# A change to a kernel

A Trainium2 kernel in raw Bass. Each change is traced through the code before it is run; then its result is given, and at the end why.

## The inputs

From the reference program:

~~~python
D_MODEL = 1024
BATCH = 1
SEQ = 1024
DEPTH = 1
DEC_BATCH = 8
DEC_SEQ = 8
PAST_LEN = 2048
PAGE_SIZE = 128
HEAD_DIM = 64
MIX_WIDTH = D_MODEL
RET_HEADS = MIX_WIDTH // 2 // HEAD_DIM
SWA_HEADS = MIX_WIDTH // 2 // HEAD_DIM
SWA_KV_HEADS = 2
SWA_GROUP = SWA_HEADS // SWA_KV_HEADS
WINDOW = 128
SWA_BLOCK = WINDOW
RET_CHUNK = 128
D_FF = ((8 * D_MODEL // 3 + 127) // 128) * 128
RET_W = RET_HEADS * HEAD_DIM
SWA_W = SWA_HEADS * HEAD_DIM
KV_W = SWA_KV_HEADS * HEAD_DIM
IN_COLS = 4 * RET_W + SWA_W + 2 * KV_W
LN_EPS = 1e-5
GN_EPS = 1e-5
DN_ALPHA = (2.0 * DEPTH) ** 0.25
DN_BETA = (8.0 * DEPTH) ** -0.25
kernel_name = "hymba_retention_swa_sink_macaron_deepnorm_step"
_drawn_inputs = setup_inputs
def setup_inputs(seed: int = 0) -> dict:
    key = jax.random.key(seed)
    ks = jax.random.split(key, 18)
    n = lambda i, shape: jax.random.normal(ks[i], shape, jnp.float32)
    return {
        "x_prompt": n(0, (BATCH, SEQ, D_MODEL)),
        "x_sample": n(1, (DEC_BATCH, DEC_SEQ, D_MODEL)),
        "state_ret": 0.5 * n(2, (DEPTH, DEC_BATCH, RET_HEADS, HEAD_DIM, HEAD_DIM)),
        "cache_swa_k": n(3, (DEPTH, DEC_BATCH, WINDOW, SWA_KV_HEADS, HEAD_DIM)),
        "cache_swa_v": n(4, (DEPTH, DEC_BATCH, WINDOW, SWA_KV_HEADS, HEAD_DIM)),
        "ln_gain": 1.0 + 0.02 * n(5, (DEPTH, 3, D_MODEL)),
        "ln_bias": 0.02 * n(6, (DEPTH, 3, D_MODEL)),
        "w_in": n(7, (DEPTH, D_MODEL, IN_COLS)) * D_MODEL ** -0.5,
        "ret_gn_w": 1.0 + 0.02 * n(8, (DEPTH, RET_W)),
        "swa_sinks": 0.5 * n(9, (DEPTH, SWA_HEADS)),
        "w_out": n(10, (DEPTH, MIX_WIDTH, D_MODEL)) * (MIX_WIDTH ** -0.5 * DN_BETA),
        "ffn1_gate": n(11, (DEPTH, D_MODEL, D_FF)) * D_MODEL ** -0.5,
        "ffn1_up": n(12, (DEPTH, D_MODEL, D_FF)) * D_MODEL ** -0.5,
        "ffn1_down": n(13, (DEPTH, D_FF, D_MODEL)) * (D_FF ** -0.5 * DN_BETA),
        "ffn2_gate": n(14, (DEPTH, D_MODEL, D_FF)) * D_MODEL ** -0.5,
        "ffn2_up": n(15, (DEPTH, D_MODEL, D_FF)) * D_MODEL ** -0.5,
        "ffn2_down": n(16, (DEPTH, D_FF, D_MODEL)) * (D_FF ** -0.5 * DN_BETA),
    }
def setup_inputs(seed=0):
    import zlib
    import numpy as np
    out = dict(_drawn_inputs(seed))
    spreads = {}
    factors = {'ret_gn_w': 8.0, 'swa_sinks': 7.676}
    for name, (base, spread) in spreads.items():
        noise = np.random.default_rng([zlib.crc32(name.encode()), seed]).standard_normal(out[name].shape)
        drawn = base * np.exp(spread * noise) if base else spread * noise
        out[name] = __import__('jax').numpy.asarray(drawn.astype(out[name].dtype))
    for name, factor in factors.items():
        out[name] = (out[name] * factor).astype(out[name].dtype)
    return out
~~~

## The kernel

This version passes the check below. Parts that the changes do not touch are left out, as marked.

~~~python
from contextlib import ExitStack
import numpy as np
import concourse.bass as bass
from concourse import mybir
F32 = mybir.dt.float32
F32R = mybir.dt.float32r
ACT = mybir.ActivationFunctionType
ALU = mybir.AluOpType
AX = mybir.AxisListType
P = 128
D_MODEL = 1024
D_FF = 2816
KT = D_MODEL // P
FT = D_FF // P
SEQ = 1024
DEC_BATCH, DEC_SEQ = 8, 8
DEC = DEC_BATCH * DEC_SEQ
TOK = SEQ + DEC
HEADS, HD = 8, 64
PAIRS = HEADS // 2
# ... lines 21 to 23 left out
BLOCKS = SEQ // P
EPS = 1e-5
ALPHA = 2.0 ** 0.25
QSCALE = HD ** -0.5
MASKED = -1e30
CHUNKS = [(0, 362), (362, 726), (726, TOK)]
CW = max(b - a for a, b in CHUNKS)
RET, SWA = 0, 1
class Core:
    def __init__(self, nc, semaphore, banks):
        self.nc, self.semaphore, self.banks = nc, semaphore, banks
# ... lines 35 to 45 stand in the diff
    def __init__(self, nc, at):
        self.nc, self.at = nc, at
    def put(self, name, shape, dtype=F32):
        t = self.nc.alloc_sbuf_tensor_at(name, shape, dtype, offset=self.at)
        self.at += -(-int(np.prod(shape[1:])) * 4 // 32) * 32
        return t
def three_passes(pe, out, weights, moving, first, last):
    (wh, wl), (xh, xl) = weights, moving
    pe.matmul(out, wh, xh, start=first, stop=False)
    pe.matmul(out, wh, xl, start=False, stop=False)
    return pe.matmul(out, wl, xh, start=False, stop=last)
def load_stage(core, x_in, small_in, small, ones_mean, ones_head, eps, acc, xh, xl):
    sem = lambda n: core.semaphore("load_" + n)
    x_loaded = [sem(f"x_loaded{c}") for c in range(len(CHUNKS))]
    small_loaded, hi_done, lo_done, scaled, filled = map(
        sem, ("small_loaded", "hi_done", "lo_done", "scaled", "filled"))
    def sync_x(sp, c):
        a, b = CHUNKS[c]
        sp.dma_start(acc[:, :, a:b], x_in[:, :, a:b]).then_inc(x_loaded[c], 16)
    def sync_small(sp):
        sp.dma_start(small[:, 0:SMALL_W], small_in).then_inc(small_loaded, 16)
        sp.wait_ge(small_loaded, 16)
    def gpsimd(pool):
        pool.memset(ones_mean[:, :], 1.0 / D_MODEL).then_inc(filled, 1)
        pool.memset(ones_head[:, :], 0.0).then_inc(filled, 1)
        pool.memset(eps[:, :], EPS).then_inc(filled, 1)
        pool.wait_ge(filled, 3)
        for h in range(2):
            d = slice(HD * h, HD * h + HD)
            pool.memset(ones_head[d, d], 1.0 / HD).then_inc(filled, 1)
        pool.wait_ge(filled, 5)
    def scalar(act, c):
        a, b = CHUNKS[c]
        act.wait_ge(x_loaded[c], 16)
        act.activation(xh[:, :, a:b], acc[:, :, a:b], ACT.Copy).then_inc(hi_done, 1)
    def vector(dve):
        for c, (a, b) in enumerate(CHUNKS):
            dve.wait_ge(hi_done, c + 1)
            dve.tensor_tensor(xl[:, :, a:b], acc[:, :, a:b], xh[:, :, a:b].bitcast(F32),
                              ALU.subtract).then_inc(lo_done, 1)
            dve.wait_ge(lo_done, c + 1)
            dve.tensor_scalar(acc[:, :, a:b], acc[:, :, a:b], 2 * ALPHA, None, ALU.mult).then_inc(scaled, 1)
    return Stage(sync_x=sync_x, sync_small=sync_small, gpsimd=gpsimd, scalar=scalar, vector=vector,
                 x_ready=lo_done, acc_ready=(scaled, len(CHUNKS)))
def ffn_stage(core, tag, at, stage_at, w_in, acc, xh, xl, x_ready, x_halves, acc_ready, norm, last_norm=None,
              room=None):
    m = Layout(core.nc, at)
    w_hi = [[m.put(f"{tag}w_hi{s}{j}", [P, KT, P], F32R) for j in range(3)] for s in range(2)]
    w_lo = [[m.put(f"{tag}w_lo{s}{j}", [P, KT, P], F32R) for j in range(3)] for s in range(2)]
# ... lines 95 to 98 left out
    stage = Layout(core.nc, stage_at).put(tag + "stage", [P, 3, D_MODEL])
    GATE, UP, DOWN = range(3)
    NC_ = len(CHUNKS)
    DOWNS = KT * NC_
    sem = lambda n: core.semaphore(tag + n)
    gate_ps, up_ps, down_ps = core.banks[0:2], core.banks[2:4], core.banks[4:8]
    staged = [sem(f"staged{j}") for j in range(3)]
    hi_done = sem("hi_done")
# ... lines 107 to 113 left out
    down_free = sem("down_free")
    A, B = FT - 2, FT - 1
# ... lines 116 to 129 left out
    def sync_early(sp):
        if room:
            sp.wait_ge(*room)
        for j in range(3):
            sp.dma_start(stage[:, j, :], w_in[0, :, j, :]).then_inc(staged[j], 16)
    def sync(sp):
        with sp.Fori(1, FT) as f:
            for j in (GATE, UP):
                sp.wait_ge(gu_split, 2 * f - 1 + j)
                sp.dma_start(stage[:, j, :], w_in[bass.ds(f, 1), :, j, :].rearrange("a p n -> (a p) n")).then_inc(staged[j], 16)
            sp.wait_ge(down_split, f)
            sp.dma_start(stage[:, DOWN, :], w_in[bass.ds(f, 1), :, DOWN, :].rearrange("a p n -> (a p) n")).then_inc(staged[DOWN], 16)
    def round_part(act, f, s, j):
        act.wait_ge(staged[j], 16 * f + 16)
        act.activation(w_hi[s][j][:, :, :].rearrange("p k n -> p (k n)"), stage[:, j, :],
                       ACT.Copy).then_inc(hi_done, 1)
# ... lines 146 to 148 left out
    def scalar(act):
# ... lines 150 to 154 left out
        def round_h(f, s, c):
            a, b = CHUNKS[c]
            act.wait_ge(pair_free, 2 + number(f, c) + 1)
            act.activation(h_hi[s][:, a:b], h_full[:, buffer_of(f, s, c), 0:b - a],
                           ACT.Copy).then_inc(h_hi_done, 1)
        def step(f, s):
            if not (isinstance(f, int) and f == 0):
                act.wait_ge(up_done, 3 * f)
            round_part(act, f + 1, 1 - s, GATE)
            round_part(act, f + 1, 1 - s, UP)
            silu_chunk(f, s, 0)
            silu_chunk(f, s, 1)
            round_h(f, s, 0)
            silu_chunk(f, s, 2)
            round_h(f, s, 1)
            round_h(f, s, 2)
            if not (isinstance(f, int) and f == 0):
                act.wait_ge(down_done, DOWNS * f)
            round_part(act, f + 1, 1 - s, DOWN)
# ... lines 174 to 178 left out
        act.wait_ge(up_done, 3 * A)
# ... lines 180 to 182 left out
        act.wait_ge(down_done, DOWNS * A)
# ... lines 184 to 194 left out
    def split(pool, f, s):
        for j, done in ((GATE, gu_split), (UP, gu_split), (DOWN, down_split)):
            pool.wait_ge(hi_done, 3 * f + j + 1)
            pool.tensor_tensor(w_lo[s][j][:, :, :].rearrange("p k n -> p (k n)"), stage[:, j, :],
                               w_hi[s][j][:, :, :].rearrange("p k n -> p (k n)").bitcast(F32),
                               ALU.subtract).then_inc(done, 1)
# ... lines 201 to 207 left out
    def tensor(pe):
        def gate_or_up(f, s, c, j):
            a, b = CHUNKS[c]
            ps, done = ((gate_ps, gate_done), (up_ps, up_done))[j]
# ... lines 212 to 216 left out
            mm.then_inc(done, 1)
        def gate_up(f, s, c, between=lambda: None):
            if isinstance(f, int) and f == 0:
                pe.wait_ge(x_ready, x_halves * (c + 1))
            pe.wait_ge(pair_free, number(f, c) + (2 if isinstance(f, int) and (f, c) == LAST[-1] else 1))
# ... lines 222 to 224 left out
        def down(f, s):
            pe.wait_ge(down_split, f + 1)
            n = 0
            for d in range(KT):
                for c, (a, b) in enumerate(CHUNKS):
                    if d == 0:
                        pe.wait_ge(h_lo_done, number(f, c) + 1)
                    pe.wait_ge(down_free, DOWNS * f + n + 1 + DOWNS - 4)
# ... lines 233 to 236 left out
        def last_downs(c):
            a, b = CHUNKS[c]
            pe.wait_ge(h_lo_done, max(number(A, c), number(B, c)) + 1)
            if c == 0:
                pe.wait_ge(down_split, FT)
            for d in range(KT):
                n = KT * c + d
                pe.wait_ge(down_free, DOWNS * (A + 1) + n + 1 - 4)
# ... lines 245 to 249 left out
        def step(f, s):
            for c in range(NC_):
                gate_up(f, s, c)
            down(f - 1, 1 - s)
# ... lines 254 to 267 left out
        gate_up(A, 0, 2, between=lambda: norm.mean(pe, 0))
# ... lines 269 to 273 left out
    def vector(dve):
# ... lines 275 to 298 left out
        def add_down(f):
            n = 0
            for d in range(KT):
                for a, b in CHUNKS:
                    dve.wait_ge(down_free, DOWNS * f + n + 1)
                    dve.wait_ge(down_done, DOWNS * f + n + 1)
                    dve.tensor_tensor(acc[:, d, a:b], down_ps[n % 4][:, 0:b - a], acc[:, d, a:b],
                                      ALU.add).then_inc(down_free, 1)
                    n += 1
        def add_last(c, ds=range(KT)):
            a, b = CHUNKS[c]
            for d in ds:
                n = KT * c + d
                dve.wait_ge(down_free, DOWNS * A + NC_ * d + c + 1)
                dve.wait_ge(down_done, DOWNS * A + n + 1)
                dve.tensor_tensor(acc[:, d, a:b], down_ps[n % 4][:, 0:b - a], acc[:, d, a:b],
                                  ALU.add).then_inc(down_free, 1)
        def final(c):
            return down_free, DOWNS * (A + 1) + KT * (c + 1)
        def step(f, s):
            h_tile(f, s)
            add_down(f - 1)
        h_tile(0, 0)
        dve.wait_ge(*acc_ready)
        dve.sem_inc(down_free, DOWNS)
        tiles(dve, step)
        h_and_split(A, 0, 0)
        add_down(A - 1)
        h_and_split(A, 0, 1)
# ... lines 328 to 330 left out
        norm.gather(dve, 0, final(0))
        norm.centre(dve, 0)
        h_and_split(A, 0, 2)
        add_last(1, range(4))
        norm.fold(dve, 0)
        add_last(1, range(4, KT))
        norm.normalise(dve, 0)
        h_and_split(B, 1, 2)
        norm.centre(dve, 1, (0,))
# ... lines 340 to 355 stand in the diff
        self.scale, self.acc, self.gain, self.bias, self.ones, self.eps = scale, acc, gain, bias, ones_mean, eps
        self.work, self.rstd, self.xh, self.xl = work, rstd, xh, xl
        self.rescale, self.y_out = rescale, y_out
        self.mean_ps, self.var_ps = banks
        sem = lambda n: core.semaphore(tag + n)
        self.gathered, self.mean_done, self.centred, self.squared, self.folded, self.var_done = map(
            sem, ("gathered", "mean_done", "centred", "squared", "folded", "var_done"))
        self.std_done, self.rstd_done, self.scaled, self.affine, self.hi_done, self.lo_done = map(
            sem, ("std_done", "rstd_done", "scaled", "affine", "hi_done", "lo_done"))
        self.rescaled, self.stored = sem("rescaled"), sem("stored")
        self.x_ready = self.lo_done
        self.acc_ready = (self.rescaled, len(CHUNKS))
    def half(self, h):
        return slice(KT // 2 * h, KT // 2 * h + KT // 2)
    def mean(self, pe, c):
        a, b = CHUNKS[c]
        pe.wait_ge(self.gathered, 3 * c + 3)
        pe.matmul(self.mean_ps[:, 0:b - a], self.ones[:, :], self.work[:, 0, a:b],
                  start=True, stop=True).then_inc(self.mean_done, 1)
    def variance(self, pe, c):
        a, b = CHUNKS[c]
        pe.wait_ge(self.folded, 3 * c + 3)
        if c:
            pe.wait_ge(self.std_done, c)
        pe.matmul(self.var_ps[:, 0:b - a], self.ones[:, :], self.work[:, 0, a:b],
                  start=True, stop=True).then_inc(self.var_done, 1)
    def add_tiles(self, dve, c, src, done):
        a, b = CHUNKS[c]
        dve.tensor_tensor(self.work[:, 0:4, a:b], src[:, 0:4, a:b], src[:, 4:8, a:b], ALU.add).then_inc(done, 1)
        for i, n in enumerate((2, 1)):
            dve.wait_ge(done, 3 * c + i + 1)
            dve.tensor_tensor(self.work[:, 0:n, a:b], self.work[:, 0:n, a:b], self.work[:, n:2 * n, a:b],
                              ALU.add).then_inc(done, 1)
    def gather(self, dve, c, acc_done):
        dve.wait_ge(*acc_done)
        if c:
            dve.wait_ge(self.centred, 2 * c)
        self.add_tiles(dve, c, self.acc, self.gathered)
# ... lines 394 to 401 left out
    def fold(self, dve, c):
        dve.wait_ge(self.squared, 2 * c + 2)
        self.add_tiles(dve, c, self.work, self.folded)
    def normalise(self, dve, c):
        a, b = CHUNKS[c]
        dve.wait_ge(self.std_done, c + 1)
        dve.reciprocal(self.rstd[:, a:b], self.rstd[:, a:b]).then_inc(self.rstd_done, 1)
        dve.wait_ge(self.rstd_done, c + 1)
        dve.wait_ge(self.centred, 2 * c + 2)
        for h in range(2):
            k = self.half(h)
            dve.scalar_tensor_tensor(self.acc[:, k, a:b], self.acc[:, k, a:b], self.scale,
                                     self.rstd[:, a:b].unsqueeze(1).to_broadcast([P, KT // 2, b - a]),
                                     ALU.mult, ALU.mult).then_inc(self.scaled, 1)
        for h in range(2):
            dve.wait_ge(self.scaled, 2 * c + h + 1)
            for k in range(KT // 2 * h, KT // 2 * h + KT // 2):
                i = dve.tensor_scalar(self.acc[:, k, a:b], self.acc[:, k, a:b], self.gain[:, k:k + 1],
                                      self.bias[:, k:k + 1], ALU.mult, ALU.add)
            i.then_inc(self.affine, 1)
    def low_part(self, eng, c):
        a, b = CHUNKS[c]
        for h in range(2):
            k = self.half(h)
            eng.wait_ge(self.hi_done, 2 * c + h + 1)
            if c:
                eng.wait_ge(self.lo_done, 2 * c)
            eng.tensor_tensor(self.xl[:, k, a:b], self.acc[:, k, a:b], self.xh[:, k, a:b].bitcast(F32),
                              ALU.subtract).then_inc(self.lo_done, 1)
    def finish(self, dve, c):
        a, b = CHUNKS[c]
        dve.wait_ge(self.lo_done, 2 * c + 2)
        dve.tensor_scalar(self.acc[:, :, a:b], self.acc[:, :, a:b], self.rescale, None,
                          ALU.mult).then_inc(self.rescaled, 1)
    def square(self, act, c):
        a, b = CHUNKS[c]
        for h in range(2):
            k = self.half(h)
            act.wait_ge(self.centred, 2 * c + h + 1)
            act.activation(self.work[:, k, a:b], self.acc[:, k, a:b], ACT.Square,
                           scale=self.scale).then_inc(self.squared, 1)
    def deviation(self, act, c):
        a, b = CHUNKS[c]
        act.wait_ge(self.var_done, c + 1)
        act.activation(self.rstd[:, a:b], self.var_ps[:, 0:b - a], ACT.Sqrt,
                       bias=self.eps[:, 0:1]).then_inc(self.std_done, 1)
    def round(self, act, c):
        a, b = CHUNKS[c]
        for h in range(2):
            act.wait_ge(self.affine, 2 * c + h + 1)
            k = self.half(h)
            act.activation(self.xh[:, k, a:b], self.acc[:, k, a:b], ACT.Copy).then_inc(self.hi_done, 1)
# ... lines 454 to 460 left out
def weight_buffers(m, tag):
    stage = m.put(tag + "stage", [P, 2, D_MODEL])
    w_hi = [m.put(f"{tag}w_hi{s}", [P, D_MODEL], F32R) for s in range(2)]
    w_lo = [m.put(f"{tag}w_lo{s}", [P, D_MODEL], F32R) for s in range(2)]
    return stage, w_hi, w_lo
def project_tile(pe, out, w_hi, w_lo, xh, xl, a, b):
    for k in range(KT):
        d = slice(P * k, P * k + P)
        mm = three_passes(pe, out[:, 0:b - a], (w_hi[:, d], w_lo[:, d]), (xh[:, k, a:b], xl[:, k, a:b]),
                          k == 0, k == KT - 1)
    return mm
TOKEN_TILES = BLOCKS + 1
TURN_BATCHES = [(0, 3), (3, 6), (6, 9)]
# ... lines 474 to 492 stand in the diff
    hi_done, lo_done = sem("hi_done"), sem("lo_done")
    proj_done = sem("proj_done")
    proj_free = sem("proj_free")
    turned = sem("turned")
    turn_free = sem("turn_free")
    k_copied = sem("k_copied")
    zeroed = sem("zeroed")
    def sync_early(sp):
        for s in range(2):
            sp.dma_start(stage[:, s, :], w_in[s]).then_inc(staged[s], 16)
    def sync(sp):
        with sp.Fori(1, TILES // 2) as i:
            for s in range(2):
                sp.wait_ge(lo_done, 2 * i + s - 1)
# ... lines 507 to 519 stand in the diff
            act.wait_ge(proj_done, 3 + 12 * t + n + 1)
            ps = proj_ps[n % 4][:, 0:b - a]
            if j == Q:
                out, func = q_t[:, bass.ds(t, 1), a:b].rearrange("p o n -> p (o n)"), ACT.Copy
            elif j == K:
                out, func = k_turn[:, a:b], ACT.Copy
            elif j == V:
                out, func = v_turn[:, a:b], ACT.Copy
            else:
                out, func = gate_t[:, bass.ds(t, 1), a:b].rearrange("p o n -> p (o n)"), ACT.Silu
            act.activation(out, ps, func).then_inc(proj_free, 1)
        def evacuate(t, j):
            if j == K:
                act.wait_ge(turned, 6 * t + 3)
                act.wait_ge(k_copied, 3 + 3 * t)
            if j == V:
# ... lines 536 to 595 stand in the diff
                    a, b = tile_tokens(u)
# ... lines 597 to 621 stand in the diff
        def step(t):
            for j in (K, V):
                for n, (u0, u1) in enumerate(TURN_BATCHES):
                    dve.wait_ge(turned, 6 + 6 * t + 3 * (j - K) + n + 1)
                    heads = bass.ds(t * P, P)
                    for u in range(u0, u1):
                        rows = P if u < BLOCKS else DEC
                        ps = turn_ps[n][0:rows, P * (u - u0):P * (u - u0) + P]
                        if j == V:
                            i = dve.tensor_copy(v_tok[0:rows, u, heads], ps)
                        else:
                            decay = (k_decay if u < BLOCKS else k_decay_dec)[0:rows, bass.ds(2 * t, 2)]
                            i = dve.tensor_tensor(
                                k_tok[0:rows, u, heads].rearrange("p (h n) -> p h n", h=2),
                                ps.rearrange("p (h n) -> p h n", h=2),
                                decay.unsqueeze(2).to_broadcast([rows, 2, HD]), ALU.mult)
                    i.then_inc(turn_free, 1)
        with dve.Fori(0, PAIRS) as t:
            step(t)
    return Stage(sync_early=sync_early, scalar_early=scalar_early, gpsimd_early=gpsimd_early,
                 scalar_second=scalar_second, gpsimd_second=gpsimd_second,
                 sync=sync, scalar=scalar, gpsimd=gpsimd, tensor=tensor, vector=vector)
def retention_stage(core, at, tables, g_chunk, g_dec, state_in, q_t, k_t, k_tok, v_tok, state_out,
                    state_dec_out):
    tag = "rt_"
    m = Layout(core.nc, at)
    mask = m.put(tag + "mask", [P, 2, PAIRS, P])
    q_decay = m.put(tag + "q_decay", [P, PAIRS, P])
    mask_dec = m.put(tag + "mask_dec", [P, 2, PAIRS, DEC])
    q_decay_dec = m.put(tag + "q_decay_dec", [P, PAIRS, DEC])
    own = m.put(tag + "own", [P, DEC_BATCH])
# ... lines 653 to 657 left out
    LAST = BLOCKS
    sem = lambda n: core.semaphore(tag + n)
    score_ps, out_ps, kv_ps = [core.banks[0:2], core.banks[2:4]], core.banks[4:6], core.banks[6:8]
    tables_in, dec_in = sem("tables_in"), sem("dec_in")
    scored, masked, q_ready, kv_done, state_done, out_done, out_read, owned, stored, dec_state_done, \
        zeroed = map(sem, ("scored", "masked", "q_ready", "kv_done", "state_done", "out_done",
# ... lines 664 to 669 left out
    def sync(sp):
# ... lines 671 to 675 left out
        sp.wait_ge(state_done, PAIRS * BLOCKS)
        sp.dma_start(state_out, state[(BLOCKS - 1) % 2][:, :, :]).then_inc(stored, 16)
# ... lines 678 to 696 left out
    def tensor(pe):
# ... lines 698 to 715 left out
        def output(n):
            a, b, w = tokens(n)
            pe.wait_ge(masked, 2 * n + 2)
            if n == LAST:
                pe.wait_ge(zeroed, 1)
# ... lines 721 to 749 left out
        for t in range(PAIRS):
            if t < 2:
                pe.wait_ge(state_done, PAIRS * BLOCKS)
# ... lines 753 to 759 left out
    def vector(dve):
        dve.wait_ge(tables_in, 80)
        for n in range(LAST + 1):
            a, b, w = tokens(n)
            if n == LAST:
                dve.wait_ge(out_done, n - 1)
                dve.memset(probs[n % 2][DEC:P, :, :], 0.0).then_inc(zeroed, 1)
# ... lines 767 to 787 left out
        for t in range(PAIRS):
            dve.wait_ge(kv_done, BLOCKS + t + 1)
# ... lines 790 to 792 left out
    def scalar(act):
        for n in range(LAST + 1):
# ... lines 795 to 797 left out
            for h in range(2):
                d = slice(HD * h, HD * h + HD)
                act.activation(q_t[d, :, a:b], out_ps[h][d, 0:w * PAIRS].rearrange("p (t i) -> p t i", i=w),
                               ACT.Copy).then_inc(out_read, 1)
    return Stage(sync=sync, gpsimd=gpsimd, tensor=tensor, vector=vector, scalar=scalar)
def group_norm_stage(core, at, gn_sum, gn_spread, ones_head, eps, gn_w, o_t, gate_t, mix_hi, mix_lo):
# ... lines 804 to 809 left out
    sem = lambda n: core.semaphore(tag + n)
    mean_ps, var_ps, spread_ps = core.banks[0:2], core.banks[2:4], core.banks[4:8]
    tables_in, mean_done, centred, squared, var_done, std_done, rstd_done, spread_done, scaled, \
        gated, hi_done, lo_done = map(sem, (
            "tables_in", "mean_done", "centred", "squared", "var_done", "std_done", "rstd_done",
            "spread_done", "scaled", "gated", "hi_done", "lo_done"))
    N = len(CHUNKS)
# ... lines 817 to 820 left out
    def tensor(pe):
# ... lines 822 to 829 left out
        def variance(c):
            a, b = CHUNKS[c]
            pe.wait_ge(squared, c + 1)
            if c >= 2:
                pe.wait_ge(std_done, c - 1)
            for t in range(PAIRS):
                mm = pe.matmul(var_ps[c % 2][0:HEADS, 0:b - a], sum_w[:, t, :], squares[c % 2][:, t, 0:b - a],
                               start=t == 0, stop=t == PAIRS - 1)
            mm.then_inc(var_done, 1)
# ... lines 839 to 883 left out
    def scalar(act):
        def square(c):
            a, b = CHUNKS[c]
            act.wait_ge(centred, PAIRS * c + PAIRS)
            if c >= 2:
                act.wait_ge(var_done, c - 1)
            act.activation(squares[c % 2][:, :, 0:b - a], o_t[:, :, a:b], ACT.Square).then_inc(squared, 1)
        def deviation(c):
            a, b = CHUNKS[c]
            act.wait_ge(var_done, c + 1)
            if c >= 2:
                act.wait_ge(spread_done, PAIRS * (c - 1))
            act.activation(rstd[c % 2][:, 0:b - a], var_ps[c % 2][0:HEADS, 0:b - a], ACT.Sqrt,
                           bias=eps[0:HEADS, 0:1]).then_inc(std_done, 1)
        def round_mix(c):
            a, b = CHUNKS[c]
            act.wait_ge(gated, PAIRS * c + PAIRS)
            act.activation(mix_hi[:, 0:PAIRS, a:b], o_t[:, :, a:b], ACT.Copy).then_inc(hi_done, 1)
# ... lines 902 to 907 left out
    def gpsimd(pool):
        for c, (a, b) in enumerate(CHUNKS):
            pool.wait_ge(hi_done, c + 1)
            pool.tensor_tensor(mix_lo[:, 0:PAIRS, a:b], o_t[:, :, a:b], mix_hi[:, 0:PAIRS, a:b].bitcast(F32),
                               ALU.subtract).then_inc(lo_done, 1)
    return Stage(sync=sync, tensor=tensor, vector=vector, scalar=scalar, gpsimd=gpsimd)
def attention_projection_stage(core, at, w_in, xh, xl, ident, q_t, k_t, v_tok):
    tag = "ap_"
    m = Layout(core.nc, at)
    stage, w_hi, w_lo = weight_buffers(m, tag)
    v_turn = m.put(tag + "v_turn", [P, TOK])
    K, V = PAIRS, PAIRS + 1
    TILES = PAIRS + 2
    sem = lambda n: core.semaphore(tag + n)
    ps, turn_ps = core.banks[0:6], core.banks[6:8]
    staged = [sem(f"staged{s}") for s in range(2)]
    hi_done, lo_done = sem("hi_done"), sem("lo_done")
    proj_done = sem("proj_done")
    proj_free = sem("proj_free")
    turned, turn_free, zeroed = sem("turned"), sem("turn_free"), sem("zeroed")
    def sync(sp):
        for s in range(2):
            sp.dma_start(stage[:, s, :], w_in[s]).then_inc(staged[s], 16)
        with sp.Fori(1, TILES // 2) as i:
            for s in range(2):
                sp.wait_ge(lo_done, 2 * i + s - 1)
                sp.dma_start(stage[:, s, :], w_in[bass.ds(2 * i + s, 1), :, :].rearrange("a p n -> (a p) n")).then_inc(staged[s], 16)
    def scalar(act):
        act.sem_inc(proj_free, 6)
        def round_tile(i, s):
            act.wait_ge(staged[s], 16 * i + 16)
            act.activation(w_hi[s][:, :], stage[:, s, :], ACT.Copy).then_inc(hi_done, 1)
# ... lines 940 to 987 left out
def attention_stage(core, at, at_caches, tables, sinks, sinks_dec, caches, q_t, k_t, v_tok, ident,
# ... lines 989 to 993 left out
    SLOTS = 3
# ... lines 995 to 1006 left out
    sem = lambda n: core.semaphore(tag + n)
    score_ps, turn_ps, out_ps = [core.banks[0:2], core.banks[2:4]], core.banks[4:6], core.banks[6:8]
    tables_in, dec_in, scored, biased, maxed, topped, negated, sunk, exped, sink_exped, summed, inverted, \
        normed, turn_done, turn_read, out_done, hi_done, lo_done, stored, cached, q_ordered = map(sem, (
# ... lines 1011 to 1047 left out
    def tensor(pe):
# ... lines 1049 to 1089 left out
        def output(i):
# ... lines 1091 to 1103 left out
            else:
                first = 1 if n == 0 else 0
# ... lines 1106 to 1118 left out
    def vector(dve):
# ... lines 1120 to 1152 left out
        def low_part(i):
            n, h = ITEMS[i]
            d = slice(HD * h, HD * h + HD)
            dve.wait_ge(hi_done, i + 1)
            if n == BLOCKS:
# ... lines 1158 to 1163 left out
                x.then_inc(lo_done, 1)
            else:
                dve.tensor_tensor(mix_lo[d, PAIRS:2 * PAIRS, P * n:P * n + P],
                                  out_ps[h][d, :].rearrange("p (t q) -> p t q", t=GROUP),
                                  mix_hi[d, PAIRS:2 * PAIRS, P * n:P * n + P].bitcast(F32),
                                  ALU.subtract).then_inc(lo_done, 1)
# ... lines 1170 to 1177 left out
    def scalar(act):
# ... lines 1179 to 1202 left out
        def high_part(i):
# ... lines 1204 to 1206 left out
            if n == BLOCKS:
# ... lines 1208 to 1212 left out
                x.then_inc(hi_done, 1)
            else:
                act.activation(mix_hi[d, PAIRS:2 * PAIRS, P * n:P * n + P],
                               out_ps[h][d, :].rearrange("p (t q) -> p t q", t=GROUP), ACT.Copy).then_inc(hi_done, 1)
# ... lines 1217 to 1238 left out
def output_projection_stage(core, at, w_out, mix_hi, mix_lo, xh, xl, acc, norm):
    tag = "op_"
    m = Layout(core.nc, at)
    SLOTS = 3
    stage = m.put(tag + "stage", [P, 2, D_MODEL])
    w_hi = [m.put(f"{tag}w_hi{s}", [P, D_MODEL], F32R) for s in range(SLOTS)]
    w_lo = [m.put(f"{tag}w_lo{s}", [P, D_MODEL], F32R) for s in range(SLOTS)]
    sem = lambda n: core.semaphore(tag + n)
# ... lines 1247 to 1249 left out
    hi_done, lo_done = sem("hi_done"), sem("lo_done")
    proj_done = sem("proj_done")
    proj_free = sem("proj_free")
    summed = sem("summed")
    N = len(CHUNKS)
    def sync(sp):
        for s in range(2):
            sp.dma_start(stage[:, s, :], w_out[s]).then_inc(staged[s], 16)
        for n in range(2, N * KT):
            sp.wait_ge(lo_done, n - 1)
            sp.dma_start(stage[:, n % 2, :], w_out[n % KT]).then_inc(staged[n % 2], 16)
    def scalar(act):
        def round_tiles(n0, n1):
            for n in range(n0, n1):
                act.wait_ge(staged[n % 2], 16 * (n // 2) + 16)
                if n >= SLOTS:
                    act.wait_ge(proj_done, n - SLOTS + 1)
                act.activation(w_hi[n % SLOTS][:, :], stage[:, n % 2, :], ACT.Copy).then_inc(hi_done, 1)
# ... lines 1268 to 1276 left out
    def gpsimd(pool):
        for n in range(N * KT):
            pool.wait_ge(hi_done, n + 1)
            pool.tensor_tensor(w_lo[n % SLOTS][:, :], stage[:, n % 2, :], w_hi[n % SLOTS][:, :].bitcast(F32),
                               ALU.subtract).then_inc(lo_done, 1)
    def tensor(pe):
        def items(c, ds):
            a, b = CHUNKS[c]
            for d in ds:
                n = KT * c + d
                pe.wait_ge(lo_done, n + 1)
                pe.wait_ge(proj_free, n + 1)
                project_tile(pe, ps[n % BANKS], w_hi[n % SLOTS], w_lo[n % SLOTS], mix_hi, mix_lo, a, b).then_inc(proj_done, 1)
# ... lines 1290 to 1296 left out
    def vector(dve):
        dve.sem_inc(proj_free, BANKS)
        def sums(c, ds):
            a, b = CHUNKS[c]
            for d in ds:
                n = KT * c + d
                dve.wait_ge(proj_done, n + 1)
                dve.scalar_tensor_tensor(acc[:, d, a:b], xh[:, d, a:b].bitcast(F32), ALPHA, ps[n % BANKS][:, 0:b - a],
                                         ALU.mult, ALU.add).then_inc(proj_free, 1)
                dve.wait_ge(proj_free, BANKS + n + 1)
# ... lines 1307 to 1329 left out
    return Stage(sync=sync, scalar=scalar, gpsimd=gpsimd, tensor=tensor, vector=vector,
                 products_done=(proj_done, KT * N))
SMALL = {}
# ... lines 1333 to 1340 left out
        core = Core(
            nc=nc, semaphore=lambda name: ctx.enter_context(nc.semaphore(name)),
            banks=[ctx.enter_context(nc.psum_tensor(f"bank{n}", [P, 512], F32)) for n in range(8)])
# ... lines 1344 to 1351 left out
def decoder_layer(core, i, o):
# ... lines 1353 to 1355 left out
    xh = base.put("x_hi", [P, KT, TOK], F32R)
    xl = base.put("x_lo", [P, KT, TOK], F32R)
# ... lines 1358 to 1361 left out
    part = lambda name: small[:, SMALL[name]]
# ... lines 1363 to 1365 left out
    free = base.at
# ... lines 1367 to 1370 left out
    ret_gate = m.put("ret_gate", [P, PAIRS, TOK])
    m = Layout(nc, free)
    ret_k = m.put("ret_k", [P, PAIRS, TOK])
    ret_k_tok = m.put("ret_k_tok", [P, TOKEN_TILES, HEADS * HD])
    ret_v_tok = m.put("ret_v_tok", [P, TOKEN_TILES, HEADS * HD])
    ret_at = m.at
    m = Layout(nc, free)
    mix_hi = m.put("mix_hi", [P, KT, TOK], F32R)
    mix_lo = m.put("mix_lo", [P, KT, TOK], F32R)
    mix_end = m.at
    m = Layout(nc, mixer_at)
    att_q = m.put("att_q", [P, PAIRS, TOK])
    att_k = m.put("att_k", [P, TOK])
    att_v_tok = m.put("att_v_tok", [P, TOKEN_TILES, P])
    caches_at = m.at
# ... lines 1386 to 1400 stand in the diff
            load.sync_x(sp, 0)
            ffn1.sync_early(sp)
            load.sync_x(sp, 1)
            load.sync_x(sp, 2)
            load.sync_small(sp)
            ret_proj.sync_early(sp)
            ffn1.sync(sp)
            ret_proj.sync(sp)
        @block.gpsimd
        def _(pool):
            load.gpsimd(pool)
# ... lines 1412 to 1418 stand in the diff
            ret_proj.gpsimd(pool)
        @block.scalar
        def _(act):
            load.scalar(act, 0)
            ffn1.scalar_early(act)
            load.scalar(act, 1)
            load.scalar(act, 2)
            ret_proj.scalar_early(act)
            ffn1.scalar(act)
            ret_proj.scalar_second(act)
            norm1.deviation(act, 1)
            norm1.round(act, 1)
            norm1.square(act, 2)
            norm1.deviation(act, 2)
            norm1.round(act, 2)
            ret_proj.scalar(act)
        @block.vector
        def _(dve):
            load.vector(dve)
            ffn1.vector(dve)
            norm1.low_part(dve, 2)
            ret_proj.vector(dve)
        @block.tensor
        def _(pe):
            ffn1.tensor(pe)
            ret_proj.tensor(pe)
    one_stage_block(nc, retention_stage(core, ret_at, i, part("g_chunk"), part("g_dec"), i["state"], ret_q, ret_k,
                                        ret_k_tok, ret_v_tok, o["state_prompt"], o["state_dec"]))
    one_stage_block(nc, group_norm_stage(core, mix_end, i["gn_sum"], i["gn_spread"], ones_head, eps, part("gn_w"),
                                         ret_q, ret_gate, mix_hi, mix_lo))
    one_stage_block(nc, attention_projection_stage(core, mix_end, i["w_att"], xh, xl, ident, att_q, att_k, att_v_tok))
    one_stage_block(nc, attention_stage(core, mix_end, caches_at, i, part("sinks"), part("sinks_dec"),
# ... lines 1451 to 1454 left out
    out_proj = output_projection_stage(core, mix_end, i["w_out"], mix_hi, mix_lo, xh, xl, acc, norm2)
    norm3 = Norm(core, "n3_", 0.5, acc, gain(2), shift(2), ones_mean, eps, norm_work, norm_rstd,
                 (core.banks[1], core.banks[3]), y_out=o["y"])
    ffn2 = ffn_stage(core, "f2_", free, stage_at, i["ffn2"], acc, xh, xl, norm2.x_ready, 2, norm2.acc_ready,
                     norm3, norm2, room=out_proj.products_done)
    with nc.Block() as block:
        @block.sync
        def _(sp):
            out_proj.sync(sp)
            ffn2.sync_early(sp)
            ffn2.sync(sp)
            norm3.store(sp)
        @block.gpsimd
        def _(pool):
# ... lines 1469 to 1475 stand in the diff
            ffn2.scalar_early(act)
            norm2.square(act, 2)
            norm2.deviation(act, 2)
            norm2.round(act, 2)
            ffn2.scalar(act)
            norm3.deviation(act, 1)
            norm3.square(act, 2)
            norm3.deviation(act, 2)
        @block.vector
        def _(dve):
            out_proj.vector(dve)
            ffn2.vector(dve)
        @block.tensor
        def _(pe):
# ... lines 1490 to 1497 stand in the diff
    log_g = np.log1p(-np.exp2(-5.0 - head))
    halves = lambda t: np.repeat(t.reshape(PAIRS, 2).T, HD, axis=0)
    idx = np.arange(P)
    tok = np.arange(DEC)
    seq, pos = tok // DEC_SEQ, tok % DEC_SEQ
    def decay_mask(dist, valid):
        e = np.where(valid[None], np.exp(np.where(valid, dist, 0)[None] * log_g[:, None, None]), 0.0) * QSCALE
# ... lines 1505 to 1622 left out
~~~

## The check

Each version is built for the chip and then run in the instruction-level simulator with its race detector on. The run must end, and the outputs must be finite and agree with the reference within bounds. A version can fail by a data race, a semaphore race, a deadlock, NaN or inf, wrong values, a read of memory that it has not written, or a refusal by the build. The simulator fills memory that was never written with NaN and refuses most reads of bytes that still belong to an earlier tile.

## Change 1, to the kernel above

~~~diff
--- before.py
+++ after.py
@@ -35,11 +35,13 @@
 class Stage:
     def __init__(self, sync=None, scalar=None, gpsimd=None, tensor=None, vector=None, sync_early=None,
                  sync_x=None, sync_small=None, scalar_second=None, gpsimd_second=None,
+                 second_ready=None,
                  scalar_early=None, gpsimd_early=None, x_ready=None, acc_ready=None,
                  products_done=None, end=None):
         self.sync, self.scalar, self.gpsimd, self.tensor, self.vector = sync, scalar, gpsimd, tensor, vector
         self.sync_x, self.sync_small = sync_x, sync_small
         self.scalar_second, self.gpsimd_second = scalar_second, gpsimd_second
+        self.second_ready = second_ready
         self.sync_early, self.scalar_early, self.gpsimd_early = sync_early, scalar_early, gpsimd_early
         self.x_ready, self.acc_ready, self.products_done, self.end = x_ready, acc_ready, products_done, end
 class Layout:
@@ -340,16 +342,16 @@
         add_last(2, range(2))
         norm.centre(dve, 1, (1,))
         add_last(2, range(2, KT))
+        norm.fold(dve, 1)
         norm.gather(dve, 2, final(2))
-        norm.fold(dve, 1)
+        norm.normalise(dve, 1)
         norm.centre(dve, 2)
-        norm.normalise(dve, 1)
         norm.fold(dve, 2)
         norm.normalise(dve, 2)
     return Stage(sync_early=sync_early, scalar_early=scalar_early, gpsimd_early=gpsimd_early,
                  sync=sync, scalar=scalar, gpsimd=gpsimd, tensor=tensor, vector=vector,
                  products_done=(down_done, DOWNS * (A + 1)), end=m.at,
-                 acc_ready=(down_free, DOWNS * (A + 1) + 2 * KT))
+                 second_ready=(down_free, DOWNS * (A + 1) + 2 * KT), acc_ready=(down_free, DOWNS * (A + 2)))
 class Norm:
     def __init__(self, core, tag, scale, acc, gain, bias, ones_mean, eps, work, rstd, banks,
                  xh=None, xl=None, rescale=None, y_out=None):
@@ -474,19 +476,19 @@
 def tile_tokens(n):
     return (P * n, P * n + P) if n < BLOCKS else (SEQ, TOK)
 def retention_projection_stage(core, at, first_at, w_in, w_small, xh, xl, ident, q_t, k_t, gate_t, k_tok, v_tok,
-                               norm, room):
+                               norm, room, banks_free):
     k_decay, k_decay_dec = w_small
     tag = "rp_"
     m = Layout(core.nc, at)
+    k_turn = m.put(tag + "k_turn", [P, TOK])
+    v_turn = m.put(tag + "v_turn", [P, TOK])
     first = Layout(core.nc, first_at)
     stage = first.put(tag + "stage", [P, 2, D_MODEL])
-    w_hi, w_lo = ([at_.put(f"{tag}{part}{s}", [P, D_MODEL], F32R) for s, at_ in enumerate((first, m))]
+    w_hi, w_lo = ([place.put(f"{tag}{part}{j}", [P, D_MODEL], F32R) for j, place in enumerate((first, m, m, m))]
                   for part in ("w_hi", "w_lo"))
-    k_turn = m.put(tag + "k_turn", [P, TOK])
-    v_turn = m.put(tag + "v_turn", [P, TOK])
     Q, K, V, GATE = range(4)
     TILES = 4 * PAIRS
-    FIRST = [(Q, 0), (Q, 1), (K, 0), (K, 1), (Q, 2), (K, 2)]
+    FIRST = [(c, j) for c in range(len(CHUNKS)) for j in range(4)]
     sem = lambda n: core.semaphore(tag + n)
     proj_ps, turn_ps = core.banks[4:8], core.banks[0:3]
     staged = [sem(f"staged{s}") for s in range(2)]
@@ -507,13 +509,14 @@
                 sp.dma_start(stage[:, s, :], w_in[bass.ds(2 * i + s, 1), :, :].rearrange("a p n -> (a p) n")).then_inc(staged[s], 16)
     def round_tile(act, t, j):
         act.wait_ge(staged[j % 2], 32 * t + 16 * (j // 2) + 16)
-        act.activation(w_hi[j % 2][:, :], stage[:, j % 2, :], ACT.Copy).then_inc(hi_done, 1)
+        act.activation(w_hi[j][:, :], stage[:, j % 2, :], ACT.Copy).then_inc(hi_done, 1)
     def scalar_early(act):
         act.sem_inc(proj_free, 4)
         round_tile(act, 0, 0)
     def scalar_second(act):
         act.wait_ge(*room)
         round_tile(act, 0, 1)
+        round_tile(act, 0, 2)
     def scalar(act):
         def evacuate_chunk(t, j, c, n):
             a, b = CHUNKS[c]
@@ -536,60 +539,71 @@
                 act.wait_ge(turned, 6 * t + 6)
             for c in range(len(CHUNKS)):
                 evacuate_chunk(t, j, c, 3 * j + c)
-        def next_tile(t, j, done):
-            act.wait_ge(proj_done, done)
-            round_tile(act, t + (j + 1) // 4, (j + 1) % 4)
-        def step(t, js):
-            for j in js:
-                if not (isinstance(t, int) and t == PAIRS - 1 and j == GATE):
-                    next_tile(t, j, 3 + 12 * t + 3 * j)
+        def next_tile(t, j):
+            t, j = t + (j + 1) // 4, (j + 1) % 4
+            in_first = isinstance(t, int) and t == 1
+            act.wait_ge(proj_done, 3 + len(FIRST) - 4 + j + 1 if in_first else 3 + 12 * (t - 1) + 3 * j + 3)
+            round_tile(act, t, j)
+        def step(t, last):
+            for j in range(4):
+                if not (last and j == GATE):
+                    next_tile(t, j)
                 evacuate(t, j)
-        for n, (j, c) in enumerate(FIRST):
-            if n == len(FIRST) - 1:
-                next_tile(0, K, 3 + n)
+        for n, (c, j) in enumerate(FIRST):
+            if n == 2:
+                round_tile(act, 0, GATE)
+            if n == len(FIRST) - 3:
+                next_tile(0, GATE)
             evacuate_chunk(0, j, c, n)
-        step(0, (V, GATE))
-        with act.Fori(1, PAIRS - 1) as t:
-            step(t, range(4))
-        step(PAIRS - 1, range(4))
+        step(1, False)
+        with act.Fori(2, PAIRS - 1) as t:
+            step(t, False)
+        step(PAIRS - 1, True)
     def split(pool, t, j):
         pool.wait_ge(hi_done, 4 * t + j + 1)
-        pool.tensor_tensor(w_lo[j % 2][:, :], stage[:, j % 2, :], w_hi[j % 2][:, :].bitcast(F32),
+        pool.tensor_tensor(w_lo[j][:, :], stage[:, j % 2, :], w_hi[j][:, :].bitcast(F32),
                            ALU.subtract).then_inc(lo_done, 1)
     def gpsimd_early(pool):
         pool.sem_inc(k_copied, 3)
         split(pool, 0, 0)
     def gpsimd_second(pool):
         split(pool, 0, 1)
-        pool.memset(k_tok[:, BLOCKS, :], 0.0).then_inc(zeroed, 1)
-        pool.memset(v_tok[:, BLOCKS, :], 0.0).then_inc(zeroed, 1)
+        split(pool, 0, 2)
     def gpsimd(pool):
-        def step(t, js, last):
-            for j in js:
+        def copy_k(t, c, filled):
+            a, b = CHUNKS[c]
+            pool.wait_ge(proj_free, filled)
+            pool.tensor_copy(k_t[:, bass.ds(t, 1), a:b].rearrange("p o n -> p (o n)"),
+                             k_turn[:, a:b]).then_inc(k_copied, 1)
+        def step(t, last):
+            for j in range(4):
                 if not (last and j == GATE):
                     split(pool, t + (j + 1) // 4, (j + 1) % 4)
                 if j == K:
-                    for c, (a, b) in enumerate(CHUNKS):
-                        pool.wait_ge(proj_free, 4 + 12 * t + 3 * K + c + 1)
-                        pool.tensor_copy(k_t[:, bass.ds(t, 1), a:b].rearrange("p o n -> p (o n)"),
-                                         k_turn[:, a:b]).then_inc(k_copied, 1)
-        step(0, (K, V, GATE), False)
+                    for c in range(len(CHUNKS)):
+                        copy_k(t, c, 4 + 12 * t + 3 * K + c + 1)
+        split(pool, 0, GATE)
+        pool.memset(k_tok[:, BLOCKS, :], 0.0).then_inc(zeroed, 1)
+        pool.memset(v_tok[:, BLOCKS, :], 0.0).then_inc(zeroed, 1)
+        for c in range(len(CHUNKS)):
+            copy_k(0, c, 4 + 4 * c + K + 1)
+        split(pool, 1, Q)
         with pool.Fori(1, PAIRS - 1) as t:
-            step(t, range(4), False)
-        step(PAIRS - 1, range(4), True)
+            step(t, False)
+        step(PAIRS - 1, True)
     def tensor(pe):
         pe.sem_inc(turned, 6)
         pe.sem_inc(proj_done, 3)
         def project_chunk(t, j, c, n):
             a, b = CHUNKS[c]
             pe.wait_ge(proj_free, 12 * t + n + 1)
-            project_tile(pe, proj_ps[n % 4], w_hi[j % 2], w_lo[j % 2], xh, xl, a, b).then_inc(proj_done, 1)
+            project_tile(pe, proj_ps[n % 4], w_hi[j], w_lo[j], xh, xl, a, b).then_inc(proj_done, 1)
         def project(t, j):
             pe.wait_ge(lo_done, 4 * t + j + 1)
             for c in range(len(CHUNKS)):
                 project_chunk(t, j, c, 3 * j + c)
         def turn(t, src, j):
-            pe.wait_ge(proj_free, 4 + 12 * t + 3 * j + 3)
+            pe.wait_ge(proj_free, 4 + (len(FIRST) if isinstance(t, int) else 12 * t + 3 * j + 3))
             for n, (u0, u1) in enumerate(TURN_BATCHES):
                 pe.wait_ge(turn_free, 6 * t + 3 * (j - K) + n + 1)
                 for u in range(u0, u1):
@@ -597,25 +611,27 @@
                     mm = pe.transpose(turn_ps[n][0:b - a, P * (u - u0):P * (u - u0) + P],
                                       src[:, a:b], ident[:, :])
                 mm.then_inc(turned, 1)
-        def rest(t):
+        pe.wait_ge(*banks_free)
+        for n, (c, j) in enumerate(FIRST):
+            if c == 0:
+                pe.wait_ge(lo_done, j + 1)
+            if n == 1:
+                norm.variance(pe, 1)
+            if n == 2:
+                norm.mean(pe, 2)
+            if n == 6:
+                norm.variance(pe, 2)
+            pe.wait_ge(norm.x_ready, 2 * c + 2)
+            project_chunk(0, j, c, n)
+        turn(0, k_turn, K)
+        turn(0, v_turn, V)
+        with pe.Fori(1, PAIRS) as t:
+            project(t, Q)
+            project(t, K)
             project(t, V)
             turn(t, k_turn, K)
             project(t, GATE)
             turn(t, v_turn, V)
-        norm.mean(pe, 2)
-        norm.variance(pe, 1)
-        for n, (j, c) in enumerate(FIRST):
-            if n < 4:
-                pe.wait_ge(lo_done, j + 1)
-            if n == 3:
-                norm.variance(pe, 2)
-            pe.wait_ge(norm.x_ready, 2 * c + 2)
-            project_chunk(0, j, c, n)
-        rest(0)
-        with pe.Fori(1, PAIRS) as t:
-            project(t, Q)
-            project(t, K)
-            rest(t)
     def vector(dve):
         dve.sem_inc(turn_free, 3)
         dve.wait_ge(zeroed, 2)
@@ -1386,15 +1402,16 @@
     norm_work = Layout(nc, x_at).put("norm_work", [P, 2 * KT, TOK])
     norm_rstd, norm_work = norm_work[:, KT - 1, :], norm_work[:, KT:2 * KT, :]
     padded = lambda n: -(-4 * n // 32) * 32
-    between_at = free + 12 * padded(D_MODEL) + 4 * padded(TOK) + 2 * padded(3 * CW)
-    stage_at = between_at + 4 * 4 * D_MODEL
+    stage_at = free + 12 * padded(D_MODEL) + 4 * padded(TOK) + 2 * padded(3 * CW)
+    first_at = stage_at + padded(3 * D_MODEL)
     load = load_stage(core, i["x"], i["small"], small, ones_mean, ones_head, eps, acc, xh, xl)
     norm1 = Norm(core, "n1_", 0.5, acc, gain(0), shift(0), ones_mean, eps, norm_work, norm_rstd,
                  (core.banks[1], core.banks[3]), xh, xl)
     ffn1 = ffn_stage(core, "f1_", free, stage_at, i["ffn1"], acc, xh, xl, load.x_ready, 1, load.acc_ready, norm1)
-    ret_proj = retention_projection_stage(core, ret_at, between_at, i["w_ret"],
+    ret_proj = retention_projection_stage(core, ret_at, first_at, i["w_ret"],
                                           (part("k_decay"), part("k_decay_dec")), xh, xl, ident, ret_q, ret_k,
-                                          ret_gate, ret_k_tok, ret_v_tok, norm1, ffn1.products_done)
+                                          ret_gate, ret_k_tok, ret_v_tok, norm1, ffn1.products_done,
+                                          ffn1.acc_ready)
     with nc.Block() as block:
         @block.sync
         def _(sp):
@@ -1412,7 +1429,7 @@
             ffn1.gpsimd_early(pool)
             ret_proj.gpsimd_early(pool)
             ffn1.gpsimd(pool)
-            norm1.gather(pool, 1, ffn1.acc_ready)
+            norm1.gather(pool, 1, ffn1.second_ready)
             norm1.low_part(pool, 0)
             ret_proj.gpsimd_second(pool)
             norm1.low_part(pool, 1)
@@ -1469,7 +1486,7 @@
             out_proj.gpsimd(pool)
             ffn2.gpsimd_early(pool)
             ffn2.gpsimd(pool)
-            norm3.gather(pool, 1, ffn2.acc_ready)
+            norm3.gather(pool, 1, ffn2.second_ready)
         @block.scalar
         def _(act):
             out_proj.scalar(act)
@@ -1490,8 +1507,8 @@
             out_proj.tensor(pe)
             norm2.mean(pe, 2)
             ffn2.tensor(pe)
+            norm3.variance(pe, 1)
             norm3.mean(pe, 2)
-            norm3.variance(pe, 1)
             norm3.variance(pe, 2)
 def shape_constants():
     head = np.arange(HEADS, dtype=np.float64)
~~~

### Trace

1. The hunks in order.
- `Stage`: new field `second_ready`.
- `ffn_stage.vector`: the tail becomes fold 1, gather 2, normalise 1, centre 2. `second_ready` is `DOWNS * (A + 1) + 2 * KT`, and `acc_ready` becomes `DOWNS * (A + 2)`.
- `retention_projection_stage` layout: `k_turn` and `v_turn` come first. `w_hi` and `w_lo` grow from two to four buffers. `FIRST` grows from 6 items to 12, ordered chunk by chunk.
- `round_tile`, `scalar_second`: index `w_hi[j]`, and tile 2 is also rounded early.
- `scalar`, `split`, `gpsimd_second`, `gpsimd`: new order and new `proj_done`/`proj_free` counts. The memsets move later.
- `tensor`: waits `banks_free`, then weaves `variance(1)`, `mean(2)`, `variance(2)` into `FIRST` at n = 1, 2, 6.
- `decoder_layer`: `stage_at` moves down and `first_at` follows it. `banks_free` is passed in.
- The blocks: pool gathers wait on `second_ready`, and norm3's `variance(1)` goes before `mean(2)`.

2. The `down_free` counts. A = 20, DOWNS = 24. It starts at 24, `add_down` for f = 0..19 adds 480, and `add_last` adds 24, so the end is 528. `acc_ready` is 24 * 22 = 528 and `final(2)` is 504 + 24 = 528. `second_ready` is 504 + 16 = 520, which is the old `acc_ready` number. The counts agree, and `pe.wait_ge(*banks_free)` covers every DVE read of banks 4 to 7 before the projection reuses them.

3. Space, relative to `free`. `ret_k` is 17408 bytes, and `ret_k_tok` and `ret_v_tok` are 18432 each, so `ret_at` is 54272. The turns (2 * 4352) end at 62976. `w_hi[1..3]` end at 75264 and `w_lo[1..3]` at 87552. `stage_at` is 49152 + 17408 + 2 * 4384 = 75328, and `first_at` is 75328 + 12288 = 87616. The m layout ends 64 bytes below `first_at`. The far end is 87616 + 16384 = 104000, the same as before (75328 + 16384 + 12288). There is no growth.

4. Does `w_lo[1..3]`, which lies over ffn1's `stage`, or `w_hi[1..3]`, which lies over its h buffers, hit live data? ScalarE writes `w_hi[1]` after `act.wait_ge(*room)`, with `down_done` at 24 * 21 = 504, so every last down product is complete. The pool's `w_lo` write waits `hi_done`, which follows that wait. The products themselves waited for `down_split` and `h_lo_done`, so the ffn splits are finished. This closes on the `room` line. The early buffers at `first_at` lie above ffn1's 87616 end.

5. Staging of tile 2. `round_tile(act, 0, 2)` waits `staged[0]` at 16 * 1 + 16 = 32. The DMA at i = 1, s = 0 waits `lo_done >= 1`, which `gpsimd_early` supplies. The DMA for tile 3 waits `lo_done >= 2`, from `split(pool, 0, 1)`. `scalar_second` and `gpsimd_second` therefore bring `hi_done` and `lo_done` to 3 with no need of the projection.

6. The DVE tail. `fold(1)` needs `squared` 4, from a ScalarE square of chunk 1. That call is not printed, but it belongs before `norm1.deviation(act, 1)`. `gather(2)` needs `centred` 4, which both halves of `centre(1)` give. `normalise(1)` needs `std_done` 2, hence `var_done` 2, hence PE's `variance(1)` at n = 1. PE reaches n = 1 after `banks_free` (528, from `add_last(2)`, earlier on DVE), `lo_done` 1 and 2, `x_ready` 2, and one projection. None of those waits on `normalise(1)`. At n = 2, `mean(2)` needs `gathered` 9, and `gather(2)` comes before `normalise(1)` on DVE. This part flows.

7. PE at n = 3, item (c, j) = (0, 3). The line `if c == 0: pe.wait_ge(lo_done, j + 1)` asks for `lo_done >= 4`. The fourth increment is `split(pool, 0, GATE)`, which waits `hi_done >= 4`. `hi_done` stands at 3 after `scalar_early` (one) and `scalar_second` (two). Who issues the fourth? It is `if n == 2: round_tile(act, 0, GATE)`, inside `ret_proj.scalar`.

8. What stands in front of `ret_proj.scalar` on ScalarE? The block prints `ret_proj.scalar_second`, `norm1.deviation(act, 1)`, `round(1)`, `square(2)`, `norm1.deviation(act, 2)`, `round(2)`, and then `ret_proj.scalar(act)`. The diff leaves these lines alone. `deviation(2)` executes `act.wait_ge(self.var_done, 3)`. `variance` adds one per chunk, and the third increment is `norm.variance(pe, 2)`, placed at `if n == 6`. PE stands at n = 3, so the cycle is: PE n = 3 waits for `lo_done` 4, the pool waits for `hi_done` 4, ScalarE waits for `var_done` 3, and PE supplies that only at n = 6.

9. Could another increment break the cycle? `lo_done` rises only in `split` and `hi_done` only in `round_tile`. The printed `sem_inc` calls touch `proj_free`, `k_copied`, `turned`, `proj_done` and `turn_free`. For norm1, chunk 2's variance can come only after `fold(dve, 2)`, the second-last DVE call of ffn1. Its one printed call is the one in `ret_proj.tensor`. The waits are in program order on each queue, and the Trainium skill page on PSUM describes only LDWEIGHTS being pulled ahead on TensorE, while MATMULs start in order. A wait cannot be skipped. The cycle stands.

10. A second cycle lies behind the first. Even with `lo_done` at 4, n = 4 executes `pe.wait_ge(proj_free, 5)`. `scalar_early` gives 4, and the fifth comes from `evacuate_chunk` for n = 0, also inside `ret_proj.scalar` behind `deviation(2)`. PE would stop at n = 4, still short of n = 6. In the old order `variance(2)` sat at n == 3, before any projection needing a fifth bank, and the old `FIRST` used only tiles 0 and 1 in its first four items.

11. The remaining places, briefly. For `next_tile(0, GATE)` the wait becomes 3 + 12 - 4 + 1 = 12, so 9 products are done, item 8 (Q, chunk 2) the last of them, and `w_hi[0]` is free. For t = 1, j = 1 the wait is 13, so item 9 is done. For t = 2, j = 0 it is 3 + 12 + 3 = 18, which is 15 products, the end of Q of t = 1. `turn(0, ...)` waits `proj_free` 16, all 12 evacuations. `copy_k(0, c)` waits 4 + 4c + 2, the K item of chunk c. In the last block, norm3's new PE order matches the DVE order of `fold(1)` before `gather(2)`. These counts hold.

12. Weighing. The accesses examined before the stall are ordered by `room`, `banks_free` and the norm semaphores, and no earlier fault was found. The wait cycle of steps 7 and 8 does not depend on timing: PE reaches n = 3 on every schedule and stays there while ScalarE sits in `deviation(2)`. Step 10 gives an independent second cycle. The forecast is a deadlock in the first block, between PE, GpSimd and ScalarE.

Verdict before the run: it deadlocks (chance of passing: 2 in 100).

### Result

The version deadlocked.

~~~text
DeadlockException: Deadlock detected!
simulate(): machine quiescent with 25 timeline(s) still parked — deadlock:
  core 0 I-1389: parked on SemWait { wait: SyncWait { sync_type: semaphore, id: 114, ant_name: Some("n1_std_done"), wait_mode: sem_ge_imm, wait_value: Some(3), wait_reg: None }, receive_overhead_ns: 7 }
  core 0 I-250: parked on SemWait { wait: SyncWait { sync_type: semaphore, id: 138, ant_name: Some("rp_hi_done"), wait_mode: sem_ge_imm, wait_value: Some(4), wait_reg: None }, receive_overhead_ns: 35 }
  core 0 I-3262: parked on SemWait { wait: SyncWait { sync_type: semaphore, id: 139, ant_name: Some("rp_lo_done"), wait_mode: sem_ge_imm, wait_value: Some(4), wait_reg: None }, receive_overhead_ns: 12 }
  core 0 I-542: parked on SemWait { wait: SyncWait { sync_type: semaphore, id: 113, ant_name: Some("n1_var_done"), wait_mode: sem_ge_imm, wait_value: Some(3), wait_reg: None }, receive_overhead_ns: 8 }
[cut]
~~~

## Trying a fix

Steps 7, 8 and 10 found this. GpSimd awaits `rp_hi_done` 4 and TensorE `rp_lo_done` 4; ScalarE awaits `n1_var_done` 3 and VectorE `n1_std_done` 3. The list is cut. `variance(2)` must precede the n = 3 `lo_done` wait, also clearing step 10's cycle.

~~~diff
--- before.py
+++ after.py
@@ -614,4 +614,6 @@
         pe.wait_ge(*banks_free)
         for n, (c, j) in enumerate(FIRST):
+            if n == 3:
+                norm.variance(pe, 2)
             if c == 0:
                 pe.wait_ge(lo_done, j + 1)
@@ -620,6 +622,4 @@
             if n == 2:
                 norm.mean(pe, 2)
-            if n == 6:
-                norm.variance(pe, 2)
             pe.wait_ge(norm.x_ready, 2 * c + 2)
             project_chunk(0, j, c, n)
~~~

`variance(2)` needs `folded` 9, which `variance(1)` and `mean(2)` at n = 1 and 2 make reachable. ScalarE then passes `deviation(2)` and `round(2)`, rounds GATE and evacuates, giving `lo_done` 4 and `proj_free` 5. No address or count changes. The risk is a race in the reused buffers or a wrong count past n = 3, never yet run; the recounted waits for tiles 1 to 3 close, so a pass is likely. Chance of passing: 87 in 100.

The patched version passed the check.

The run confirms that the wait cycle is gone and that the counts past n = 3 hold in the simulator; the patched version was not run on a chip. The patch cures the fault by placing the producer before the waits that depend on it. It gives up part of the weave: items 3 to 5 no longer come before `variance(2)`. Moving ScalarE's GATE round and first evacuations ahead of `norm1.deviation(act, 2)` was another place to mend.

## Why change 1 failed

The rule comes from the code: each engine runs its waits in program order, so a producer may stand only behind waits that can be met without it. Before the change `variance(2)` stood at n == 3. Of `rp_lo_done` and `proj_free`, the first four items then needed only `rp_lo_done` 2 and the four initial increments of `proj_free`. The Trainium skill page on debugging hangs lists unsatisfiable semaphore waits as a cause, so a chip would hang too (not run).

The trace in hindsight. The forecast was right. Steps 7 and 8 decided it. Step 9 is false in "The printed `sem_inc` calls touch `proj_free`, `k_copied`, `turned`, `proj_done` and `turn_free`": `dve.sem_inc(down_free, DOWNS)` is printed too. The conclusion stands, as none raises `hi_done`, `lo_done` or `var_done`. Step 6 rested on an unprinted square of chunk 1; the parked wait for the third `var_done` bears out that the chain passed it. Step 10's second cycle follows from the code but is masked by the first. The patched version lacks it, since `variance(2)` now also comes before the `proj_free` wait of n = 4. The pass agrees with the space and count checks of steps 2, 3 and 11.

To carry over. When a producer's step is moved later in its own queue, or waits are put in front of it, list every wait the queue meets before it. Check that none needs, directly or through other queues, an increment that is issued only after a wait on that step.
